# A change to a kernel

A Trainium2 kernel in raw Bass. Each change is traced through the code before it is run; then its result is given, and at the end why.

## The inputs

From the reference program:

~~~python
D_MODEL = 1024
BATCH = 1
SEQ = 512
DEPTH = 2
GRID_W = 64
CTX_LEN = 256
D_MIX = D_MODEL
MLSTM_HEADS = 4
MLSTM_WIDTH = D_MIX // 2
MLSTM_HD = MLSTM_WIDTH // MLSTM_HEADS
MLSTM_CHUNK = 64
SHORT_CONV = 3
N_GATES = 4 * MLSTM_HEADS
FOURIER_HEADS = 4
FOURIER_WIDTH = D_MIX // 4
FOURIER_HD = FOURIER_WIDTH // FOURIER_HEADS
CONV_WIDTH = D_MIX - MLSTM_WIDTH - FOURIER_WIDTH
CONV_K = 31
D_FF = 4 * D_MODEL
Q_OFF = 0
K_OFF = MLSTM_WIDTH
V_OFF = 2 * MLSTM_WIDTH
O_OFF = 3 * MLSTM_WIDTH
G_OFF = 4 * MLSTM_WIDTH
MLSTM_COLS = 4 * MLSTM_WIDTH + N_GATES
F_OFF = MLSTM_COLS
C_OFF = F_OFF + FOURIER_WIDTH
P_IN = C_OFF + 2 * CONV_WIDTH
EPS = 1e-6
POS_BASE = 10000.0
DEPTH_2 = 1
HEAD_DIM = 64
NSA_HEADS = 8
NSA_KV_HEADS = 2
NSA_GROUP = NSA_HEADS // NSA_KV_HEADS
NSA_WIDTH = NSA_HEADS * HEAD_DIM
KV_WIDTH = NSA_KV_HEADS * HEAD_DIM
N_BRANCH = 3
CMP_LEN = 32
CMP_STRIDE = 16
SEL_BLOCK = 64
SEL_TOPK = 16
WINDOW = 512
FORCE_SCORE = 1e4
POOL_WINDOWS = (2, 4, 8, 16)
def setup_inputs(seed=0):
    out = dict(first_inputs(seed))
    for name, value in second_inputs(seed + 1).items():
        if name != "x":
            out[name + "_2"] = value
    return out
def setup_inputs(seed=0):
    import zlib
    import numpy as np
    out = dict(_drawn_inputs(seed))
    spreads = {}
    factors = {'b_conv_ln': 2.997, 'cmp_pos_k_2': 2.774}
    for name, (base, spread) in spreads.items():
        noise = np.random.default_rng([zlib.crc32(name.encode()), seed]).standard_normal(out[name].shape)
        drawn = base * np.exp(spread * noise) if base else spread * noise
        out[name] = __import__('jax').numpy.asarray(drawn.astype(out[name].dtype))
    for name, factor in factors.items():
        out[name] = (out[name] * factor).astype(out[name].dtype)
    return out
~~~

## The kernel

This version passes the check below. Parts that the changes do not touch are left out, as marked.

~~~python
from contextlib import ExitStack
import numpy as np
import concourse.bass as bass
from concourse import mybir
F32 = mybir.dt.float32
F32R = mybir.dt.float32r
I32 = mybir.dt.int32
ALU = mybir.AluOpType
ACT = mybir.ActivationFunctionType
AXX = mybir.AxisListType.X
P = 128
D = 1024
KC = D // P
TX, TC = 512, 256
T = TX + TC
# ... lines 16 to 18 left out
HD = 128
# ... lines 20 to 23 left out
NCMP = (TX - 32) // 16 + 1
SCALE = 64 ** -0.5
UNITS = [("nsa", c, g, tb) for c in range(4) for tb in range(4) for g in range(2)]
UNITS += [("mem", c, g, tb) for c in range(2) for tb in range(4) for g in range(2)]
PAD = CONV_K // 2
BIG = 1e30
TINY = float(np.finfo(np.float32).tiny)
# ... lines 31 to 38 left out
    at, n = {}, 0
# ... lines 40 to 44 left out
        at[name] = n
# ... lines 46 to 57 left out
        part = np.floor(rest * 2.0 ** bits) / 2.0 ** bits
# ... lines 59 to 64 left out
SLOT = 4096
UNIT = KC * P
RAWS, SPLITS = 4, 3
# ... lines 68 to 72 left out
    at, n = {}, 0
    for name, k in CONSTS:
        at[name] = (n, k)
# ... lines 76 to 80 left out
        self.sem, self.made = sem, 0
class Worker:
    def __init__(self, step):
        self.step, self.seen, self.last = step, {}, None
    def up(self, signal=None):
        signal = signal or self.step
        signal.made += 1
        self.last = (signal.sem, signal.made)
        return signal.sem, 1
    def own(self):
        return self.last
    def next(self, signal, n=1):
        self.seen[signal] = self.seen.get(signal, 0) + n
        return signal.sem, self.seen[signal]
def pt_layout():
    at, n = {}, 0
    for d in range(2):
        for s in range(6):
            for group in ((0, 1, 2, 3), (4, 5)):
                for tb in group:
                    if s >= 4 and tb < 4:
                        seen = True
                    elif (s >= 4) != (tb >= 4):
                        seen = False
                    else:
                        seen = tb >= s if d == 0 else tb <= s
# ... lines 107 to 113 left out
def pt_blocks(both):
    out = []
    for s in (4, 5, 0, 1, 2, 3):
        for d in range(2):
            first = 0 if d == 1 or s >= 4 else s
            lo, hi = (0, TX) if s >= 4 else ((s * P, TX) if d == 0 else (0, (s + 1) * P))
            out.append((s, d, lo, hi, 0, pt_at(d, s, first)))
    for j in range(2 if both else 0):
        for d in range(2):
            lo, hi = (j * P, TC) if d == 0 else (0, (j + 1) * P)
            out.append((4 + j, d, lo, hi, TX, pt_at(d, 4 + j, 4 if d == 1 else 4 + j)))
    return out
def build(nc, a):
    with ExitStack() as ctx:
        def sb(name, shape, dt=F32):
            return ctx.enter_context(nc.sbuf_tensor(name, shape, dt))
        def signal(name):
            return Signal(ctx.enter_context(nc.semaphore(name)))
        X = sb("X", [P, KC, T])
# ... lines 133 to 141 left out
        small = sb("small", [P, 96])
        with nc.sbuf_tensor("H", [P, KC * T], F32) as H, nc.sbuf_tensor("R", [P, 21528], F32) as R, \
                nc.sbuf_tensor("ring", [P, SLOTS * SLOT], F32) as ring, nc.sbuf_tensor("tmp", [P, 2 * T], F32) as tmp:
# ... lines 145 to 149 left out
        psum = ctx.enter_context(nc.psum_tensor("psum", [P, 8, 512], F32))
        def part(buf, at, *shape):
            n = int(np.prod(shape))
            v = buf[:, at:at + n]
            if len(shape) == 2:
                return v.rearrange("p (a b) -> p a b", a=shape[0])
            if len(shape) == 3:
                return v.rearrange("p (a b c) -> p a b c", a=shape[0], b=shape[1])
            if len(shape) == 4:
                return v.rearrange("p (a b c d) -> p a b c d", a=shape[0], b=shape[1], c=shape[2])
            return v
        def rounded_part(name, at, *shape):
            first = max(a for n, a in rounded if n == name and a <= at)
            return part(rounded[name, first], at - first, *shape)
        Hc = part(H, 0, KC, T)
        acol2 = part(R, 20760, 72)
        Q = O = part(R, 0, 4, T)
        K = part(R, 3072, 4, T)
        V = part(R, 6144, 6, 4, 129)
        M2 = part(R, 9240, 4, T)
        ROWS = part(R, 12312, 4, T)
        FZ = part(R, 15384, 2, T)
        PT = part(R, 12312, PT_SIZE)
        HS = part(R, 17688, 6, 4, 128)
        UPAD = part(R, 17688, 2, 828)
        CV = part(R, 19344, 2, T)
        FA = part(R, 17688, 6, 2, 2, 128)
# ... lines 177 to 180 left out
        W_HI_R = [rounded_part("ring", at, KC, P) for at in hi_at]
        W_LO_R = [rounded_part("ring", at + UNIT, KC, P) for at in hi_at]
        HID_HI_R = rounded_part("R", 0, KC, T)
        HID_LO, HID_LO_R = part(R, KC * T, KC, T), rounded_part("R", KC * T, KC, T)
        H_HI_R = rounded_part("H", 0, KC, T)
        low_at = [("R", 18456 + k * T) for k in range(4)] + [("tmp", k * T) for k in range(2)]
        low_at += [("ring", SLOT + 2 * SPLITS * UNIT + k * T) for k in range(2)]
        H_LO = [part({"R": R, "tmp": tmp, "ring": ring}[name], at, T) for name, at in low_at]
        H_LO_R = [rounded_part(name, at, T) for name, at in low_at]
        ACC = part(R, 12312, KC, T)
        GR = part(tmp, 0, 2, T)
        Q2, KS, KW = part(R, 0, 4, TX), part(R, 2048, TX), part(R, 2560, TX)
        KRAW, VRAW = part(R, 3072, TX), part(R, 3584, TX)
        VS, VW = part(R, 4096, 4, P), part(R, 4608, 4, P)
        ZN, VP, ZP = part(R, 5120, 4, TX), part(R, 7168, 2, TX), part(R, 8192, 2, TX)
        QM, ZM = part(R, 9216, 2, TX), part(R, 10240, 2, TX)
        MK, MV = part(R, 11264, 2, TC), part(R, 11776, 2, TC)
# ... lines 198 to 209 stand in the diff
            return con[:, at:at + n]
        def col(name, i=0, layer=None, n=1):
            at = COL[name if layer is None else (name, layer)] + i
            return cols[:, at:at + n]
        ident, ones, ones64, rope_turn = (const(n) for n in ("ident", "ones", "ones64", "rope_turn"))
        eps = const("eps")
        pe_step, dve_step, act_step = signal("pe_step"), signal("dve_step"), signal("act_step")
        pe_tile_for = {"dve": signal("pe_tile_for_dve"), "act": signal("pe_tile_for_act")}
        dve_bank_free, act_bank_free = signal("dve_bank_free"), signal("act_bank_free")
        bank_free = {"dve": dve_bank_free, "act": act_bank_free}
        dve_ready_pe, act_ready_pe = signal("dve_ready_for_pe"), signal("act_ready_for_pe")
        dve_ready_act, act_ready_dve = signal("dve_ready_for_act"), signal("act_ready_for_dve")
        dve_ready_sp = signal("dve_ready_for_sp")
        act_ready_pool, pool_ready_pe = signal("act_ready_for_pool"), signal("pool_ready_for_pe")
        raw_loaded = [ctx.enter_context(nc.semaphore(f"raw{i}_loaded")) for i in range(RAWS)]
        pe_norm_sum, act_norm_read = signal("pe_norm_sum"), signal("act_norm_read")
        slot_loaded = [ctx.enter_context(nc.semaphore(f"slot{i}_loaded")) for i in range(SLOTS)]
        s_first = ctx.enter_context(nc.semaphore("vectors_loaded"))
        s_x = ctx.enter_context(nc.semaphore("x_loaded"))
        s_pos = ctx.enter_context(nc.semaphore("grid_loaded"))
        s_rows = ctx.enter_context(nc.semaphore("gate_rows_moved"))
        s_mem = ctx.enter_context(nc.semaphore("mem_loaded"))
        s_tok = ctx.enter_context(nc.semaphore("positions_loaded"))
        s_out = ctx.enter_context(nc.semaphore("out_stored"))
# ... lines 234 to 240 stand in the diff
        units = []
# ... lines 242 to 260 stand in the diff
            return sq if d == 1 else rs
        @block.tensor
        def _(pe):
            w = Worker(pe_step)
            norm_reads = [0]
            def panel(src, kc, width):
                n = len(panels)
                panels.append([src, kc, width, None])
                pe.wait_ge(slot_loaded[n % SLOTS], 16 * (n // SLOTS + 1))
# ... lines 270 to 285 stand in the diff
                    pe.wait_ge(act_norm_read.sem, norm_reads[0])
                pe.wait_ge(*w.next(act_ready_pe))
                for i, (c0, n) in enumerate(streams):
                    mm = pe.matmul(psum[:, 6 + i, 0:n], ones, Hc[:, k, c0:c0 + n], start=k == 0, stop=k == chunks - 1)
                    if k == chunks - 1:
                        mm.then_inc(*w.up(pe_norm_sum))
# ... lines 292 to 295 left out
            def project(wt, chunk, streams, src, order, reader, wait_each=None):
                for i, (c0, n) in enumerate(streams):
                    b = tile(reader)
                    for k in order:
                        if wait_each and i == 0:
                            pe.wait_ge(*w.next(wait_each))
                        mm = pe.matmul(b[:, 0:n], wt[:, k, chunk * P:chunk * P + P], src(k)[:, c0:c0 + n],
                                       start=k == order[0], stop=k == order[-1])
                    mm.then_inc(*w.up(pe_tile_for[reader]))
            def project_split(src, streams, upper, lower, reader, wait_each=None):
                n = len(units)
                pe.wait_ge(*w.next(pool_ready_pe))
                hi, lo = W_HI_R[n % SPLITS], W_LO_R[n % SPLITS]
                for i, (c0, n) in enumerate(streams):
                    b = tile(reader)
                    for k in range(KC):
# ... lines 312 to 314 left out
                        pe.matmul(b[:, 0:n], hi[:, k, :], up, start=k == 0, stop=False)
                        pe.matmul(b[:, 0:n], hi[:, k, :], low, start=False, stop=False)
                        mm = pe.matmul(b[:, 0:n], lo[:, k, :], up, start=False, stop=k == KC - 1)
                    mm.then_inc(*w.up(pe_tile_for[reader]))
# ... lines 319 to 326 left out
            def ada(layer, panels_of):
                for n in panels_of:
                    wt = panel(a["w_ada"][layer, :, n * 512:(n + 1) * 512], KC, 512)
# ... lines 330 to 342 left out
            def layer_program(layer):
# ... lines 344 to 346 left out
                nb = 6 if both else 4
# ... lines 348 to 355 left out
                wt = win("conv")
# ... lines 357 to 359 left out
                wt = win("gates")
# ... lines 361 to 373 left out
                for name, some in (("k", all_streams), ("q", streams)):
                    wt = win(name)
# ... lines 376 to 389 left out
                wt = win("v")
# ... lines 391 to 427 left out
                for hd in range(HEADS):
# ... lines 429 to 449 left out
                    for d in range(2):
                        for g in ((0, 1, 2), (3, 4, 5)) if both else ((0, 1, 2), (3,)):
                            b = tile("dve")
                            for i, tb in enumerate(g):
                                keys = [s for s in (4, 5, 0, 1, 2, 3) if pt_at(d, s, tb) is not None]
# ... lines 455 to 469 left out
                for half in range(2):
                    wt = panel(a["w_out"][layer, :, half * 512:(half + 1) * 512], KC, 512)
# ... lines 472 to 511 left out
            for k in range(KC):
                pe.wait_ge(*w.next(act_ready_pe))
                if k == 0:
                    pe.wait_ge(act_norm_read.sem, norm_reads[0])
                mm = pe.matmul(psum[:, 6, 0:TC], ones, Hc[:, k, 0:TC], start=k == 0, stop=k == KC - 1)
            mm.then_inc(*w.up(pe_norm_sum))
            norm_reads[0] += 1
            pe.wait_ge(*w.next(dve_ready_pe, KC))
            wt = panel(a["w_mem_kv_2"][0], KC, 512)
            for m in range(2):
                project(wt, m, [(0, TC)], lambda k: MEM[:, k, :], list(range(KC)), "act")
            by_token(wt, range(2), 256, 256, lambda k: MEM[:, k, :], "act")
# ... lines 524 to 527 left out
            for i, (c0, n) in enumerate(PANELS2):
                wt = panel(a["w_in_2"][0, :, c0:c0 + n], KC, n)
                for m in range({1: 3, 2: 1}.get(i, 4)):
                    project(wt, m, [X_COLS], h, list(range(KC)), "act", dve_ready_pe if i == m == 0 else None)
                if i == 1:
                    by_token(wt, range(4), 384, 128, h, "act")
                if i == 2:
                    by_token(wt, range(4), 128, 152, h, "act")
                panel_done()
            for i, win in enumerate((KWIN, VWIN)):
                pe.wait_ge(*w.next(dve_ready_pe))
                wt = part(panel_raw(a["w_cmp1"][i], SLOT), 0, 32, P)
                b = tile("act")
                for j in range(32):
                    mm = pe.matmul(b[:, 0:NCMP], wt[:, j, :], win[:, :, j], start=j == 0, stop=j == 31)
                mm.then_inc(*w.up(pe_tile_for["act"]))
                panel_done()
            wt = part(panel_raw(a["w_small"], 512), 0, 4, P)
            pe.wait_ge(*w.next(act_ready_pe))
# ... lines 547 to 553 stand in the diff
                pe.matmul(b[:, 0:TX], wt[:, 2 + c, :], VP[:, c, :], start=True, stop=True).then_inc(*w.up(pe_tile_for["dve"]))
            panel_done()
            for i in range(len(heads) + 1):
                if i < len(heads):
                    pe.wait_ge(*w.next(act_ready_pe))
                    n = heads[i][1]
                    b = tile("act")
                    pe.matmul(b[:, 0:n], ones64, tmp[:, (i % 2) * TX:(i % 2) * TX + n], start=True,
                                        stop=True).then_inc(*w.up(pe_tile_for["act"]))
                if i and heads[i - 1][3]:
                    pe.wait_ge(*w.next(dve_ready_pe))
                    z, n = heads[i - 1][0:2]
# ... lines 566 to 613 stand in the diff
                for m in range(4):
                    project(wt, m, [X_COLS], lambda k: Y[:, k, :], list(range(KC)), "dve")
                panel_done()
        @block.vector
        def _(dve):
            w = Worker(dve_step)
            st = iter(tiles["dve"])
            def tile():
                return psum[:, next(st)]
            def recip_rs(c0, n):
                dve.wait_ge(*w.next(act_ready_dve))
                dve.reciprocal(rs[:, c0:c0 + n], rs[:, c0:c0 + n]).then_inc(*w.up())
            def apply_norm(streams, gslot, dst):
# ... lines 627 to 629 left out
                for k in range(KC):
                    for s, (c0, n) in enumerate(streams):
                        ins = dve.scalar_tensor_tensor(out=dst[:, k, c0:c0 + n], in0=X[:, k, c0:c0 + n],
                                                       scalar=gsc[:, gslot, k, s:s + 1], in1=rs[:, c0:c0 + n],
                                                       op0=ALU.mult, op1=ALU.mult)
                        ins.then_inc(*w.up(dve_ready_act if s == len(streams) - 1 else None))
            def apply_norm_split(streams, layer, gslot, section):
# ... lines 637 to 639 left out
                for k in range(KC + 1):
                    if k < KC:
                        for s, (c0, n) in enumerate(streams):
                            ins = dve.scalar_tensor_tensor(out=H_LO[k][:, c0:c0 + n], in0=X[:, k, c0:c0 + n],
                                                           scalar=gsc[:, gslot, k, s:s + 1], in1=rs[:, c0:c0 + n],
                                                           op0=ALU.mult, op1=ALU.mult)
                            ins.then_inc(*w.up(dve_ready_act if s == len(streams) - 1 else None))
                    if k:
                        dve.wait_ge(*w.next(act_ready_dve))
                        for s, (c0, n) in enumerate(streams):
                            ins = dve.scalar_tensor_tensor(out=H_LO_R[k - 1][:, c0:c0 + n],
# ... lines 651 to 655 left out
            def ada(layer, panels_of):
                for n in panels_of:
                    dve.wait_ge(*w.next(pe_tile_for["dve"]))
                    b = tile()
                    for s in range(2):
                        ins = dve.tensor_tensor(mod[:, layer, 4 * n:4 * n + 4, s],
# ... lines 662 to 685 left out
            def layer_program(layer):
# ... lines 687 to 811 left out
                for hd in range(HEADS):
# ... lines 813 to 839 left out
                    for d in range(2):
                        for g in ((0, 1, 2), (3, 4, 5)) if both else ((0, 1, 2), (3,)):
# ... lines 842 to 854 left out
                            for i, tb in enumerate(g):
                                if d == 0:
                                    ins = dve.tensor_scalar(HS[:, tb, hd, :], bv[:, i, 0:128], den[:, i:i + 1], None,
                                                            ALU.mult)
                                else:
                                    ins = dve.scalar_tensor_tensor(out=HS[:, tb, hd, :], in0=bv[:, i, 0:128],
# ... lines 861 to 910 left out
                for q in range(QUARTERS):
                    for k in range(KC):
                        hi, low = HID_HI_R[:, k, 0:tn], HID_LO[:, k, 0:tn]
# ... lines 914 to 932 left out
            dve.memset(small[:, :], 0.0).then_inc(*w.up())
# ... lines 934 to 936 left out
            for k in range(KC):
                dve.tensor_tensor(X[:, k, 0:TX], X[:, k, 0:TX], Hc[:, k, 0:TX], ALU.add).then_inc(*w.up())
            dve.wait_ge(*w.own())
            dve.sem_inc(*w.up(dve_ready_act))
# ... lines 941 to 945 left out
            dve.sem_inc(*w.up(dve_ready_sp))
            recip_rs(0, TC)
            dve.wait_ge(*w.own())
            for k in range(KC):
                dve.scalar_tensor_tensor(out=MEM[:, k, :], in0=MEM[:, k, :], scalar=col("g_mem_2", k),
                                               in1=rs[:, 0:TC], op0=ALU.mult, op1=ALU.mult).then_inc(*w.up(dve_ready_pe))
            dve.wait_ge(*w.own())
            dve.sem_inc(*w.up(dve_ready_act))
            dve.wait_ge(s_tok, 16)
            kk = POOLT[:, 0, :]
            dve.tensor_scalar(SIN, COS.bitcast(I32), const("rope_freq"), None, ALU.mult).then_inc(*w.up())
            dve.wait_ge(*w.own())
            dve.tensor_scalar(kk, SIN, 1.0 / TWO_PI, ROUND, ALU.mult, ALU.add).then_inc(*w.up())
            dve.wait_ge(*w.own())
            dve.tensor_scalar(kk, kk, ROUND, None, ALU.subtract).then_inc(*w.up())
            for c in TWO_PI_PARTS:
                dve.wait_ge(*w.own())
                dve.scalar_tensor_tensor(out=SIN, in0=kk, scalar=-c, in1=SIN, op0=ALU.mult, op1=ALU.add).then_inc(*w.up())
            dve.wait_ge(*w.own())
            dve.tensor_scalar(SIN, SIN, PI_BELOW, -PI_BELOW, ALU.min, ALU.max).then_inc(*w.up(dve_ready_act))
            dve.wait_ge(*w.next(act_ready_dve))
# ... lines 967 to 974 stand in the diff
                dve.scalar_tensor_tensor(out=Hc[:, k, 0:TX], in0=X[:, k, 0:TX], scalar=col("g_norm_2", k),
                                               in1=rs[:, 0:TX], op0=ALU.mult, op1=ALU.mult).then_inc(*w.up(dve_ready_pe))
            dve.wait_ge(*w.next(act_ready_dve))
            for raw, win, pos in ((KRAW, KWIN, "cmp_pos_k_2"), (VRAW, VWIN, "cmp_pos_v_2")):
                for part_ in range(2):
                    src = raw[:, 16 * part_:16 * part_ + 16 * NCMP].rearrange("p (n j) -> p n j", j=16)
                    dve.tensor_tensor(win[:, :, 16 * part_:16 * part_ + 16], src,
                                            col(pos, 16 * part_, n=16).unsqueeze(1).to_broadcast([P, NCMP, 16]),
                                            ALU.add).then_inc(*w.up())
                dve.wait_ge(*w.own())
                dve.sem_inc(*w.up(dve_ready_pe))
            dve.wait_ge(*w.next(act_ready_dve))
            for c in range(2):
                cur, lo = VP[:, c, :], 0
                where = {0: cur}
                for i, sh in enumerate((1, 2) if c == 0 else (1, 2, 4, 8)):
                    if sh == (2, 8)[c]:
                        where[0], lo = cur, 64
                    nxt = POOLT[:, i % 2, :]
                    dve.wait_ge(*w.own())
                    dve.tensor_tensor(nxt[lo:, sh:TX], cur[lo:, sh:TX], cur[lo:, 0:TX - sh], ALU.add).then_inc(*w.up())
                    dve.tensor_copy(nxt[lo:, 0:sh], cur[lo:, 0:sh]).then_inc(*w.up())
                    cur = nxt
                for lo, res in ((0, where[0]), (64, cur)):
                    r = res[lo:lo + 64, :]
                    dve.wait_ge(*w.own())
                    dve.tensor_tensor(r[:, 0:16], r[:, 0:16], const("pool_first")[lo:lo + 64, 16 * c:16 * c + 16],
                                            ALU.mult).then_inc(*w.up())
                    dve.wait_ge(*w.own())
                    vp = VP[lo:lo + 64, c, :]
                    dve.scalar_tensor_tensor(out=vp, in0=r, scalar=const("pool_inv")[lo:lo + 64, c:c + 1],
                                                   in1=vp, op0=ALU.mult, op1=ALU.subtract).then_inc(*w.up())
                dve.wait_ge(*w.own())
                dve.sem_inc(*w.up(dve_ready_pe))
            for c in range(2):
                dve.wait_ge(*w.next(pe_tile_for["dve"]))
                b = tile()
                dve.scalar_tensor_tensor(out=Y[:, 4 + c, :], in0=b[:, 0:TX], scalar=col("pool_scale_2", c),
                                              in1=ZP[:, c, :], op0=ALU.mult, op1=ALU.mult).then_inc(*w.up(dve_bank_free))
            for i in range(len(heads) + 1):
                if i < len(heads):
                    z, n, gain, _ = heads[i]
                    r = (rs, sq)[i % 2][:, 0:n]
                    dve.wait_ge(*w.next(act_ready_dve))
                    dve.reciprocal(r, r).then_inc(*w.up())
                    dve.wait_ge(*w.own())
                    dve.scalar_tensor_tensor(out=z, in0=z, scalar=col(gain), in1=r, op0=ALU.mult, op1=ALU.mult).then_inc(*w.up())
                    dve.wait_ge(*w.own())
                    dve.sem_inc(*w.up(dve_ready_act))
                    if heads[i][3]:
                        dve.wait_ge(*w.own())
                        dve.sem_inc(*w.up(dve_ready_pe))
                if i and heads[i - 1][3]:
                    z, n, _, sl = heads[i - 1]
                    dve.wait_ge(*w.next(pe_tile_for["dve"]))
                    b = tile()
                    t0, t1 = POOLT[:, 0, 0:n], POOLT[:, 1, 0:n]
                    dve.wait_ge(*w.own())
                    dve.tensor_tensor(t0, z, COS[:, sl], ALU.mult).then_inc(*w.up())
                    dve.tensor_tensor(t1, b[:, 0:n], SIN[:, sl], ALU.mult).then_inc(*w.up(dve_bank_free))
                    dve.wait_ge(*w.own())
# ... lines 1036 to 1082 stand in the diff
                z, k = (ZN, c) if kind == "nsa" else (ZM, 6 + c)
                dve.wait_ge(*w.next(pe_tile_for["dve"]))
# ... lines 1085 to 1098 stand in the diff
                dve.wait_ge(*w.next(pe_tile_for["dve"]))
                b = tile()
                dve.tensor_tensor(X[:, k, 0:TX], b[:, 0:TX], X[:, k, 0:TX], ALU.add).then_inc(*w.up(dve_bank_free))
            dve.wait_ge(*w.own())
            dve.sem_inc(*w.up(dve_ready_sp))
        @block.scalar
        def _(act):
            w = Worker(act_step)
            st = iter(tiles["act"])
            def tile():
                return psum[:, next(st)]
            def squares(src, streams, each=False):
                n = sum(q[1] for q in streams)
                for k in range(KC):
                    if each:
                        act.wait_ge(*w.next(dve_ready_act))
# ... lines 1115 to 1119 left out
            def roots(streams, count):
                for i, (c0, n) in enumerate(streams):
                    act.wait_ge(*w.next(pe_norm_sum))
                    act.activation(rs[:, c0:c0 + n], psum[:, 6 + i, 0:n], ACT.Sqrt, scale=1.0 / count,
                                   bias=eps).then_inc(*w.up(act_norm_read))
                    act.wait_ge(*w.own())
                    act.sem_inc(*w.up(act_ready_dve))
            def ada(panels_of):
                for n in panels_of:
                    act.wait_ge(*w.next(pe_tile_for["act"]))
                    b = tile()
                    act.copy(adarow[:, n % 2, :], b[:, :]).then_inc(*w.up(act_bank_free))
# ... lines 1132 to 1139 left out
            def uppers(streams, layer, section):
                for k in range(KC):
                    act.wait_ge(*w.next(dve_ready_act))
                    for s, (c0, n) in enumerate(streams):
                        m = mod[:, layer, section * 8 + k, s:s + 1]
                        ins = act.activation(H_HI_R[:, k, c0:c0 + n], H_LO[k][:, c0:c0 + n], ACT.Identity,
                                             bias=m)
# ... lines 1147 to 1152 left out
            def layer_program(layer):
# ... lines 1154 to 1184 left out
                act.activation(ROWS[0:4, 1:4:2, :], ROWS[0:4, 1:4:2, :], ACT.Exp,
                               scale=-1.0).then_inc(*w.up(act_ready_dve))
# ... lines 1187 to 1197 left out
                for k in range(2):
                    act.wait_ge(*w.next(dve_ready_act))
                    act.activation(M2[:, 2 + k, 0:tn], M2[:, 2 + k, 0:tn], ACT.Silu,
                                   scale=col("g_conv_ln", k, layer), bias=col("b_conv_ln", k, layer)).then_inc(*w.up())
# ... lines 1202 to 1214 left out
                for hd in range(HEADS):
# ... lines 1216 to 1224 left out
                    for s, d, lo, hi, t0, at in pt_blocks(both):
                        wv = PT[:, at:at + hi - lo]
                        if t0 == 0 and s >= 4:
                            act.activation(wv, g_rows(d)[:, lo:hi], ACT.Exp, scale=-1.0,
                                           bias=av[:, s, d, hd:hd + 1]).then_inc(*w.up(act_ready_dve))
# ... lines 1230 to 1238 left out
                nb = 6 if both else 4
# ... lines 1240 to 1249 left out
                first = mlp_after[layer][1]
# ... lines 1251 to 1301 left out
            def into(dst, func=ACT.Copy, n=TX):
                act.wait_ge(*w.next(pe_tile_for["act"]))
                b = tile()
                act.activation(dst, b[:, 0:n], func).then_inc(*w.up(act_bank_free))
            for c in range(4):
                into(Q2[:, c, :])
            for dst in (KRAW, VRAW, KS):
                into(dst)
            act.wait_ge(*w.own())
            act.sem_inc(*w.up(act_ready_dve))
            for i in range(4):
                into(VS[:, i, :], n=P)
            into(KW)
            for i in range(4):
                act.wait_ge(*w.next(pe_tile_for["act"]))
                b = tile()
                act.copy(VW[:, i, :], b[:, 0:P]).then_inc(*w.up())
                act.activation(GATE[:, i, :], b[:, P:P + 24], ACT.Sigmoid).then_inc(*w.up(act_bank_free))
# ... lines 1320 to 1324 left out
            act.sem_inc(*w.up(act_ready_dve))
# ... lines 1326 to 1329 left out
            for c in range(2):
                into(ZM[:, c, :], ACT.Silu)
            for dst in (HIDK, HIDV):
                into(dst, ACT.Gelu_apprx_tanh, NCMP)
            act.wait_ge(*w.own())
            act.sem_inc(*w.up(act_ready_pe))
# ... lines 1336 to 1342 stand in the diff
                act.activation(tmp[:, (i % 2) * TX:(i % 2) * TX + n], z, ACT.Square).then_inc(*w.up(act_ready_pe))
            head_square(0)
            for i in range(len(heads)):
                if i + 1 < len(heads):
                    head_square(i + 1)
                if i >= 2:
                    act.wait_ge(*w.next(dve_ready_act))
                n = heads[i][1]
                act.wait_ge(*w.next(pe_tile_for["act"]))
                b = tile()
                act.activation((rs, sq)[i % 2][:, 0:n], b[:, 0:n], ACT.Sqrt, bias=eps).then_inc(*w.up(act_bank_free))
# ... lines 1354 to 1384 stand in the diff
            for n in range(len(units)):
                pool.wait_ge(*w.next(act_ready_pool))
                pool.tensor_tensor(W_LO_R[n % SPLITS], RAW[n % RAWS], W_HI_R[n % SPLITS].bitcast(F32),
                                   ALU.subtract).then_inc(*w.up(pool_ready_pe))
        @block.sync
        def _(sp):
# ... lines 1391 to 1397 left out
            def load(n):
                src, kc, width, _ = panels[n]
# ... lines 1400 to 1407 left out
            def load_unit(n):
                if n >= RAWS:
                    sp.wait_ge(pool_ready_pe.sem, n - RAWS + 1)
                sp.dma_start(RAW[n % RAWS], units[n][0].rearrange("(k p) n -> p k n", p=P)).then_inc(raw_loaded[n % RAWS], 16)
            n = 0
            for layer in range(LAYERS):
# ... lines 1414 to 1420 left out
                stop, first = mlp_after[layer]
# ... lines 1422 to 1437 left out
def constants():
# ... lines 1439 to 1441 left out
        at, n = CONST[name]
# ... lines 1443 to 1447 left out
    turn = np.zeros((P, P))
# ... lines 1449 to 1462 left out
    hide = np.zeros((P, 4 * NCMP))
    for tb in range(4):
# ... lines 1465 to 1483 left out
def grid():
    rows = TX // 64
# ... lines 1486 to 1561 left out
~~~

## The check

Each version is built for the chip and then run in the instruction-level simulator with its race detector on. The run must end, and the outputs must be finite and agree with the reference within bounds. A version can fail by a data race, a semaphore race, a deadlock, NaN or inf, wrong values, a read of memory that it has not written, or a refusal by the build. The simulator fills memory that was never written with NaN and refuses most reads of bytes that still belong to an earlier tile.

## Change 1, to the kernel above

~~~diff
--- before.py
+++ after.py
@@ -198,12 +198,14 @@
         MEM = part(R, 12288, KC, TC)
         KWIN, VWIN = part(R, 14336, NCMP, 32), part(R, 15360, NCMP, 32)
         COS, SIN = part(R, 16384, TX), part(R, 16896, TX)
-        PROB = part(R, 17408, 2, 1152)
+        PROB = part(R, 17408, 2, 2, TX)
         GATE = part(R, 19712, 4, 24)
-        KCMP, VCMP = part(R, 19808, NCMP), part(R, 19840, P)
+        KCMP = part(R, 19808, NCMP)
         HIDK, HIDV = part(R, 19968, NCMP), part(R, 20000, NCMP)
         POOLT = part(R, 20032, 2, TX)
-        PROBT = part(R, 12288, 2, 9, P)
+        PROBT = part(R, 12288, 2, 8, P)
+        VCMP, DIAG = part(R, 14336, 4, P), part(R, 15360, 2, 2, P)
+        CMP, CMPT = part(H, 4096, 2, 4, 4, 32), part(H, 5120, 8, P)
         Y = part(H, 0, KC, TX)
         def const(name):
             at, n = CONST[name]
@@ -234,7 +236,6 @@
         panels = []
         marks = {}
         tiles = {"dve": [], "act": []}
-        shared = []
         frees = {"dve": 0, "act": 0}
         bank_turn = [(b, None, 0) for b in range(6)]
         rows_after = {}
@@ -242,19 +243,14 @@
         mlp_after = {}
         memory_after = []
         block = ctx.enter_context(nc.Block())
-        def prob_blocks(u):
+        def keys_seen(u):
             kind, _, _, tb = UNITS[u]
-            if kind == "mem":
-                return [P, 2 * P]
-            n = tb + 1
-            return [0] + [P * (1 + i) for i in range(2 * n)]
+            return (TC, 1) if kind == "mem" else ((tb + 1) * P, 2)
         heads = [(MK[:, c, :], TC, "g_k_mem_2", None) for c in range(2)]
         heads += [(Q2[:, c, :], TX, "g_q_nsa_2", slice(0, TX)) for c in range(4)]
         heads += [(KS, TX, "g_k_slc_2", slice(0, TX)), (KW, TX, "g_k_win_2", slice(0, TX))]
         heads += [(QM[:, c, :], TX, "g_q_mem_2", None) for c in range(2)]
         heads += [(KCMP, NCMP, "g_k_cmp_2", slice(31, TX, 16))]
-        def prob_at(u, j, n):
-            return P if UNITS[u][0] == "mem" else (0, P, P + n)[j]
         def Hs_gate(s, n):
             return rs[:, 0:n] if s == 0 else rs[:, TX:TX + n]
         def g_rows(d):
@@ -270,16 +266,14 @@
                 return part(ring, n % SLOTS * SLOT, kc, width)
             def panel_done():
                 panels[-1][3] = w.last
-            def tile(reader, last=None):
+            def tile(reader, last=None, turn=bank_turn):
                 last = last or reader
-                n, who, count = bank_turn.pop(0)
+                n, who, count = turn.pop(0)
                 if who:
                     pe.wait_ge(bank_free[who].sem, count)
                 tiles[reader].append(n)
-                if last != reader:
-                    shared.append(n)
                 frees[last] += 1
-                bank_turn.append((n, last, frees[last]))
+                turn.append((n, last, frees[last]))
                 return psum[:, n]
             def norm_step(k, streams, chunks):
                 if k == 0 and norm_reads[0]:
@@ -547,7 +541,9 @@
             b = tile("act")
             pe.matmul(b[:, 0:NCMP], wt[:, 0, :], HIDK, start=True, stop=True).then_inc(*w.up(pe_tile_for["act"]))
             b = tile("act")
-            pe.matmul(b[0:NCMP, 0:P], HIDV, wt[:, 1, :], start=True, stop=True).then_inc(*w.up(pe_tile_for["act"]))
+            for i in range(4):
+                mm = pe.matmul(b[32 * i:32 * i + NCMP, 0:P], HIDV, wt[:, 1, :], start=True, stop=True)
+            mm.then_inc(*w.up(pe_tile_for["act"]))
             for c in range(2):
                 pe.wait_ge(*w.next(dve_ready_pe))
                 b = tile("dve")
@@ -566,48 +562,70 @@
                     b = tile("dve")
                     pe.matmul(b[:, 0:n], rope_turn, z, start=True, stop=True).then_inc(*w.up(pe_tile_for["dve"]))
             pe.wait_ge(act_norm_read.sem, norm_reads[0])
-            bank_turn[:0] = [(6, None, 0), (7, None, 0)]
+            for _, who, count in bank_turn:
+                if who:
+                    pe.wait_ge(bank_free[who].sem, count)
+            pairs, turned_banks = [(0, None, 0), (2, None, 0)], [(4, None, 0), (5, None, 0)]
+            result_banks = [(6, None, 0), (7, None, 0)]
             def scores(u):
                 kind, c, g, tb = UNITS[u]
                 lo, hi = 64 * g, 64 * g + 64
+                n, _ = keys_seen(u)
                 if kind == "mem":
                     q, keys = QM[lo:hi, c, tb * P:tb * P + P], [MK[lo:hi, c, :]]
                 else:
-                    n = (tb + 1) * P
-                    q, keys = Q2[lo:hi, c, tb * P:tb * P + P], [KCMP[lo:hi, :], KS[lo:hi, 0:n], KW[lo:hi, 0:n]]
-                for k in keys:
-                    b = tile("dve", "act")
-                    pe.matmul(b[:, 0:k.shape[1]], q, k, start=True, stop=True).then_inc(*w.up(pe_tile_for["dve"]))
+                    q, keys = Q2[lo:hi, c, tb * P:tb * P + P], [KS[lo:hi, 0:n], KW[lo:hi, 0:n]]
+                tile("dve", "act", pairs)
+                first = tiles["dve"][-1]
+                for j, k in enumerate(keys):
+                    mm = pe.matmul(psum[:, first + j, 0:n], q, k, start=True, stop=True)
+                mm.then_inc(*w.up(pe_tile_for["dve"]))
             def turn(u):
                 pe.wait_ge(*w.next(dve_ready_pe))
-                blocks = prob_blocks(u)
-                for i in range(0, len(blocks), 4):
-                    b = tile("act")
-                    for j, at in enumerate(blocks[i:i + 4]):
-                        mm = pe.transpose(b[:, j * P:j * P + P], PROB[:, u % 2, at:at + P], ident)
+                n, branches = keys_seen(u)
+                for j in range(branches):
+                    b = tile("act", turn=turned_banks)
+                    for i in range(n // P):
+                        mm = pe.matmul(b[:, i * P:i * P + P], PROB[:, u % 2, j, i * P:i * P + P], DIAG[:, u % 2, j, :],
+                                       start=True, stop=True)
                     mm.then_inc(*w.up(pe_tile_for["act"]))
             def values(u):
                 pe.wait_ge(*w.next(act_ready_pe))
                 kind, c, g, tb = UNITS[u]
                 lo, hi = 64 * g, 64 * g + 64
                 if kind == "mem":
-                    v = [MV[:, i, (2 * c + g) * 64:(2 * c + g) * 64 + 64] for i in range(2)]
+                    v = [(MV[:, i, (2 * c + g) * 64:(2 * c + g) * 64 + 64], PROBT[:, u % 2, i, :]) for i in range(2)]
                 else:
-                    v = [VCMP[:, lo:hi]] + [VS[:, i, lo:hi] for i in range(tb + 1)]
-                    v += [VW[:, i, lo:hi] for i in range(tb + 1)]
-                b = tile("dve")
-                for i, vi in enumerate(v):
-                    mm = pe.matmul(b[lo:hi, 0:P], vi, PROBT[:, u % 2, i, :], start=i == 0, stop=i == len(v) - 1)
+                    v = [(VCMP[:, tb, lo:hi], CMPT[:, 4 * g + c, :])]
+                    v += [(VS[:, i, lo:hi], PROBT[:, u % 2, i, :]) for i in range(tb + 1)]
+                    v += [(VW[:, i, lo:hi], PROBT[:, u % 2, 4 + i, :]) for i in range(tb + 1)]
+                b = tile("dve", turn=result_banks)
+                for i, (vi, probs) in enumerate(v):
+                    mm = pe.matmul(b[lo:hi, 0:P], vi, probs, start=i == 0, stop=i == len(v) - 1)
                 mm.then_inc(*w.up(pe_tile_for["dve"]))
             pe.wait_ge(*w.next(dve_ready_pe))
-            scores(0)
-            for u in range(len(UNITS)):
-                if u + 1 < len(UNITS):
-                    scores(u + 1)
-                if u:
-                    values(u - 1)
-                turn(u)
-            values(len(UNITS) - 1)
+            for g in range(2):
+                b = tile("dve", turn=result_banks)
+                for c in range(4):
+                    for tb in range(4):
+                        o = 32 * (4 * c + tb)
+                        mm = pe.matmul(b[:, o:o + NCMP], Q2[64 * g:64 * g + 64, c, tb * P:tb * P + P],
+                                       KCMP[64 * g:64 * g + 64, :], start=True, stop=True)
+                mm.then_inc(*w.up(pe_tile_for["dve"]))
+            pe.wait_ge(*w.next(dve_ready_pe))
+            for g in range(2):
+                b = tile("act", turn=turned_banks)
+                for c in range(4):
+                    mm = pe.transpose(b[:, c * P:c * P + P], CMP[:, g, c, :, :].rearrange("p t n -> p (t n)"), ident)
+                mm.then_inc(*w.up(pe_tile_for["act"]))
+            for u in range(len(UNITS) + 3):
+                if u < len(UNITS):
+                    scores(u)
+                if 0 <= u - 2 < len(UNITS):
+                    turn(u - 2)
+                if 0 <= u - 3:
+                    values(u - 3)
+            bank_turn[:] = pairs + turned_banks + result_banks
             pe.wait_ge(*w.next(dve_ready_pe))
             for half in range(2):
                 wt = panel(a["w_out_2"][0, :, half * 512:(half + 1) * 512], KC, 512)
@@ -967,8 +985,6 @@
             dve.tensor_tensor(COS, COS, COS, ALU.mult).then_inc(*w.up())
             dve.wait_ge(*w.own())
             dve.tensor_scalar(COS, COS, -2.0, 1.0, ALU.mult, ALU.add).then_inc(*w.up())
-            dve.memset(VCMP, 0.0).then_inc(*w.up())
-            dve.memset(PROB[:, :, 0:P], 0.0).then_inc(*w.up())
             recip_rs(*X_COLS)
             dve.wait_ge(*w.own())
             for k in range(KC):
@@ -1036,47 +1052,70 @@
                     dve.tensor_tensor(z, t0, t1, ALU.add).then_inc(*w.up())
             dve.wait_ge(*w.own())
             dve.sem_inc(*w.up(dve_ready_pe))
-            def parts_of(u):
+            top = small[:, 32:64].rearrange("p (g c t) -> p g c t", g=2, c=4)
+            total = small[:, 64:96].rearrange("p (g c t) -> p g c t", g=2, c=4)
+            gates = GATE.rearrange("p t (g c j) -> p g c t j", g=2, c=4)
+            hidden = const("cmp_hide")[:, 0:4 * NCMP].rearrange("p (t n) -> p t n", t=4)
+            dve.memset(CMP.rearrange("p g c t n -> p (g c t n)"), 0.0).then_inc(*w.up())
+            dve.wait_ge(*w.own())
+            for g in range(2):
+                dve.wait_ge(*w.next(pe_tile_for["dve"]))
+                b = tile().rearrange("p (c t n) -> p c t n", c=4, t=4)
+                for c in range(4):
+                    ins = dve.tensor_tensor(CMP[:, g, c, :, 0:NCMP], b[:, c, :, 0:NCMP], hidden, ALU.add)
+                    if c < 3:
+                        ins.then_inc(*w.up())
+                ins.then_inc(*w.up(dve_bank_free))
+            seen = CMP.rearrange("p g c t n -> p (g c t) n")[:, :, 0:NCMP]
+            dve.wait_ge(*w.own())
+            dve.tensor_reduce(small[:, 32:64], seen, AXX, ALU.max).then_inc(*w.up())
+            dve.wait_ge(*w.own())
+            dve.tensor_scalar(small[:, 32:64], small[:, 32:64], -BIG / 10, None, ALU.max).then_inc(*w.up())
+            dve.wait_ge(*w.own())
+            dve.tensor_tensor(seen, seen, small[:, 32:64].unsqueeze(2).to_broadcast([P, 32, NCMP]),
+                              ALU.subtract).then_inc(*w.up(dve_ready_act))
+            dve.wait_ge(*w.next(act_ready_dve))
+            dve.tensor_reduce(small[:, 64:96], seen, AXX, ALU.add).then_inc(*w.up())
+            dve.wait_ge(*w.own())
+            dve.tensor_scalar(small[:, 64:96], small[:, 64:96], TINY, None, ALU.max).then_inc(*w.up())
+            dve.wait_ge(*w.own())
+            dve.reciprocal(small[:, 64:96], small[:, 64:96]).then_inc(*w.up())
+            dve.wait_ge(*w.own())
+            for g in range(2):
+                dve.tensor_tensor(total[:, g], total[:, g], gates[:, g, :, :, 0], ALU.mult).then_inc(*w.up())
+            dve.wait_ge(*w.own())
+            dve.tensor_tensor(seen, seen, small[:, 64:96].unsqueeze(2).to_broadcast([P, 32, NCMP]),
+                              ALU.mult).then_inc(*w.up(dve_ready_pe))
+            def highest(u):
+                n, branches = keys_seen(u)
+                o = 16 * (u % 2)
+                dve.wait_ge(*w.next(pe_tile_for["dve"]))
+                first = next(st)
+                if branches == 2:
+                    for j in range(2):
+                        b = psum[:, first + j, n - P:n]
+                        dve.tensor_tensor(b, b, const("hide_s_gt_t"), ALU.add).then_inc(*w.up())
+                    dve.wait_ge(*w.own())
+                dve.tensor_reduce(small[:, o:o + branches], psum[:, first:first + branches, 0:n], AXX,
+                                  ALU.max).then_inc(*w.up())
+                dve.wait_ge(*w.own())
+                dve.tensor_scalar(small[:, o + 4:o + 4 + branches], small[:, o:o + branches], -SCALE, None,
+                                  ALU.mult).then_inc(*w.up(dve_ready_act))
+            def over_sums(u):
                 kind, c, g, tb = UNITS[u]
-                if kind == "mem":
-                    return [(TC, 0, None)]
-                n = (tb + 1) * P
-                return [(NCMP, 0, const("cmp_hide")[:, tb * NCMP:(tb + 1) * NCMP]), (n, tb * P, const("hide_s_gt_t")),
-                        (n, tb * P, const("hide_s_gt_t"))]
-            def highest(u):
-                o = 16 * (u % 2)
-                ps = parts_of(u)
-                for j, (n, h0, hide) in enumerate(ps):
-                    dve.wait_ge(*w.next(pe_tile_for["dve"]))
-                    b = tile()
-                    if hide is not None:
-                        m = hide.shape[1]
-                        dve.tensor_tensor(b[:, h0:h0 + m], b[:, h0:h0 + m], hide, ALU.add).then_inc(*w.up())
-                        dve.wait_ge(*w.own())
-                    dve.tensor_reduce(small[:, o + j:o + j + 1], b[:, 0:n], AXX, ALU.max).then_inc(*w.up())
-                dve.wait_ge(*w.own())
-                dve.tensor_scalar(small[:, o + 4:o + 4 + len(ps)], small[:, o:o + len(ps)], -BIG / 10, -SCALE,
-                                        ALU.max, ALU.mult).then_inc(*w.up(dve_ready_act))
-            def normalise(u):
-                kind, c, g, tb = UNITS[u]
+                n, branches = keys_seen(u)
                 o = 16 * (u % 2) + 8
-                ps = parts_of(u)
                 dve.wait_ge(*w.next(act_ready_dve))
-                den = small[:, o:o + len(ps)]
-                dve.tensor_scalar(den, den, TINY, None, ALU.max).then_inc(*w.up())
-                dve.wait_ge(*w.own())
+                den = small[:, o:o + branches]
                 dve.reciprocal(den, den).then_inc(*w.up())
                 dve.wait_ge(*w.own())
                 if kind == "nsa":
                     hd = 4 * g + c
-                    dve.tensor_tensor(den, den, GATE[:, tb, 3 * hd:3 * hd + 3], ALU.mult).then_inc(*w.up())
+                    dve.tensor_tensor(den, den, GATE[:, tb, 3 * hd + 1:3 * hd + 3], ALU.mult).then_inc(*w.up())
                     dve.wait_ge(*w.own())
-                for j, (n, _, _) in enumerate(ps):
-                    at = prob_at(u, j, n)
-                    pr = PROB[:, u % 2, at:at + n]
-                    dve.tensor_scalar(pr, pr, den[:, j:j + 1], None, ALU.mult).then_inc(*w.up())
-                dve.wait_ge(*w.own())
-                dve.sem_inc(*w.up(dve_ready_pe))
+                for j in range(branches):
+                    dve.tensor_scalar(DIAG[:, u % 2, j, :], ident, den[:, j:j + 1], None,
+                                      ALU.mult).then_inc(*w.up(dve_ready_pe if j == branches - 1 else None))
             def gated(u):
                 kind, c, g, tb = UNITS[u]
                 lo, hi = 64 * g, 64 * g + 64
@@ -1085,14 +1124,13 @@
                 b = tile()
                 dve.tensor_tensor(Y[lo:hi, k, tb * P:tb * P + P], b[lo:hi, 0:P], z[lo:hi, c, tb * P:tb * P + P],
                                        ALU.mult).then_inc(*w.up(dve_bank_free))
-            highest(0)
-            for u in range(len(UNITS)):
-                normalise(u)
-                if u + 1 < len(UNITS):
-                    highest(u + 1)
-                if u:
-                    gated(u - 1)
-            gated(len(UNITS) - 1)
+            for u in range(len(UNITS) + 3):
+                if u < len(UNITS):
+                    highest(u)
+                if 0 <= u - 1 < len(UNITS):
+                    over_sums(u - 1)
+                if 0 <= u - 3:
+                    gated(u - 3)
             dve.wait_ge(*w.own())
             dve.sem_inc(*w.up(dve_ready_pe))
             for k in range(KC):
@@ -1336,7 +1374,15 @@
             into(KCMP, n=NCMP)
             act.wait_ge(*w.next(pe_tile_for["act"]))
             b = tile()
-            act.copy(VCMP[0:NCMP, :], b[0:NCMP, 0:P]).then_inc(*w.up(act_bank_free))
+            act.activation(VCMP, ident.unsqueeze(1).to_broadcast([P, 4, P]), ACT.Copy,
+                           scale=0.0).then_inc(*w.up())
+            act.wait_ge(*w.own())
+            for i in range(4):
+                rows = slice(32 * i, 32 * i + NCMP)
+                ins = act.copy(VCMP[rows, i, :], b[rows, 0:P])
+                if i < 3:
+                    ins.then_inc(*w.up())
+            ins.then_inc(*w.up(act_bank_free))
             act.wait_ge(*w.own())
             def head_square(i):
                 z, n = heads[i][0:2]
@@ -1354,31 +1400,38 @@
                 act.wait_ge(*w.own())
                 act.sem_inc(*w.up(act_ready_dve))
             act.wait_ge(*w.next(dve_ready_act, 2))
-            banks = iter(shared)
+            act.wait_ge(*w.next(dve_ready_act))
+            seen = CMP.rearrange("p g c t n -> p (g c t) n")[:, :, 0:NCMP]
+            act.activation(seen, seen, ACT.Exp, scale=SCALE).then_inc(*w.up(act_ready_dve))
+            for g in range(2):
+                act.wait_ge(*w.next(pe_tile_for["act"]))
+                b = tile()
+                act.copy(CMPT[:, 4 * g:4 * g + 4, :], b[:, :].rearrange("p (c t) -> p c t", c=4)).then_inc(*w.up(act_bank_free))
             def exps(u):
+                n, branches = keys_seen(u)
                 o = 16 * (u % 2)
-                kind, c, g, tb = UNITS[u]
                 act.wait_ge(*w.next(dve_ready_act))
-                for j, n in enumerate([TC] if kind == "mem" else [NCMP, (tb + 1) * P, (tb + 1) * P]):
-                    at = prob_at(u, j, n)
-                    act.activation(PROB[:, u % 2, at:at + n], psum[:, next(banks), 0:n], ACT.Exp, scale=SCALE,
-                                        bias=small[:, o + 4 + j:o + 5 + j], accum_out=small[:, o + 8 + j:o + 9 + j]).then_inc(*w.up(act_bank_free))
+                first = (0, 2)[u % 2]
+                for j in range(branches):
+                    act.activation(PROB[:, u % 2, j, 0:n], psum[:, first + j, 0:n], ACT.Exp, scale=SCALE,
+                                   bias=small[:, o + 4 + j:o + 5 + j],
+                                   accum_out=small[:, o + 8 + j:o + 9 + j]).then_inc(*w.up(act_bank_free if j == branches - 1 else None))
                 act.wait_ge(*w.own())
                 act.sem_inc(*w.up(act_ready_dve))
             def turned(u):
-                nb = len(prob_blocks(u))
-                for i in range(0, nb, 4):
-                    m = min(4, nb - i)
+                n, branches = keys_seen(u)
+                for j in range(branches):
                     act.wait_ge(*w.next(pe_tile_for["act"]))
                     b = tile()
-                    act.copy(PROBT[:, u % 2, i:i + m, :], b[:, 0:m * P].rearrange("p (i t) -> p i t", t=P)).then_inc(*w.up(act_bank_free))
+                    act.copy(PROBT[:, u % 2, 4 * j:4 * j + n // P, :],
+                             b[:, 0:n].rearrange("p (i t) -> p i t", t=P)).then_inc(*w.up(act_bank_free))
                 act.wait_ge(*w.own())
                 act.sem_inc(*w.up(act_ready_pe))
-            exps(0)
-            for u in range(len(UNITS)):
-                if u + 1 < len(UNITS):
-                    exps(u + 1)
-                turned(u)
+            for u in range(len(UNITS) + 2):
+                if 0 <= u - 2:
+                    turned(u - 2)
+                if u < len(UNITS):
+                    exps(u)
         @block.gpsimd
         def _(pool):
             w = Worker(None)
~~~

### Trace

1. Hunks in order.
 - Layout: PROB becomes [2,2,512] at R 17408; PROBT [2,8,128] at 12288; VCMP [4,128] at 14336; DIAG [2,2,128] at 15360; CMP and CMPT in H at 4096 and 5120.
 - `shared` and `prob_blocks` go; `keys_seen` arrives.
 - `tile` takes a `turn` list.
 - The VCMP product runs four times, at partitions 0, 32, 64, 96.
 - PE attention: banks split into `pairs` (0-1, 2-3), `turned_banks` (4, 5), `result_banks` (6, 7); the pipeline becomes scores(u), turn(u-2), values(u-3); compressed scores are done up front.
 - DVE: two memsets go; the compressed softmax, `highest` and `over_sums` are rewritten, and `gated` is called for u-3.
 - ACT: VCMP fill, compressed exp, CMPT copies, `exps`, `turned`; order turned(u-2), exps(u).

2. Spaces. PROB ends at 17408+2048 = 19456, below GATE at 19712. PROBT ends at 14336, where VCMP starts; VCMP ends at 14848 and DIAG at 15872, below COS at 16384. Y is 8*512 = 4096 long, so CMP occupies 4096-5120 and CMPT 5120-6144 of H, exactly the tail of Hc (8*768 = 6144). No overlap among live views.

3. Are the old tenants finished? VCMP overlays KWIN (14336 to 15328). ACT fills it after `act.wait_ge(*w.next(pe_tile_for["act"]))` for the HIDV product, issued after both window products; matmuls complete in program order, so KWIN has been read. DIAG overlays VWIN and is written much later. CMP overlays Hc, whose projections fed the tiles that DVE has already consumed through the heads.

4. Is every VCMP byte written? `scale=0.0` on ident writes zero everywhere; `act.wait_ge(*w.own())` precedes the four row copies of 31 rows each. The four matmuls start at column tiles 0, 32, 64, 96, each with `start=True` in its own quadrant, so none clears another's bits. Unwritten rows 31, 63, ... of the bank are not read.

5. Compressed branch. CMP is zeroed, own-waited, then columns 0:31 receive scores plus mask. Max, clamp, subtract, ACT exp after `dve_ready_act`, sum, reciprocal and gate each have a wait between them. Column 31 stays 0. The transpose gives partition 32*tb+n, matching VCMP rows; VCMP[:, tb] is zero outside its block. A fully hidden row has exp 0 and sum clamped to TINY, so stays finite. CMPT index 4*g+c matches.

6. PROB, DIAG and PROBT reuse. exps(u) rewrites PROB[u%2] after turned(u-2), which waited for turn(u-2) on PE: closed. DIAG[u%2] is rewritten in over_sums(u) after exps(u)'s increment, which follows that same wait. PROBT[u%2] is rewritten by turned(u), which waits for turn(u), issued after values(u-2): closed by PE order. `small` is reused by highest(u) after over_sums(u-2) has waited for exps(u-2): closed.

7. DVE tile order. PE appends scores(u) then values(u-3); DVE consumes highest(u) then gated(u-3). These agree, and `dve_bank_free` comes only from gated here, in order.

8. ACT bank counts. Is the number in `turn.append((n, last, frees[last]))` the increment that really frees the bank? PE counts scores(u) first, then turn(u-2). ACT executes `turned(u - 2)` first, then `exps(u)`. The orders differ, so the expected value for a pair is too low from u = 2 on.

9. First trips, with base N. exps(0) = N+1 and exps(1) = N+2 agree. At u=2 PE books scores(2) as N+3 and turn(0) as N+4 and N+5; ACT gives turned(0) N+3, N+4 and exps(2) N+5. scores(4) will wait only for N+3. However, turn(1) at iteration 3 takes banks 4 and 5 and its second tile waits for N+5, which is exps(2). PE therefore cannot reach scores(4) too soon. With two branches the wrong count is covered by this second wait. No cycle arises: exps(2) needs only highest(2) and turned(0), both issued earlier.

10. The memory units, 32 to 47, have one branch, so turn takes one bank. Let N be the total after iteration 31.
 - Iteration 32: PE books scores(32) N+1, turn(30) N+2 (bank 4), N+3 (bank 5). ACT: turned(30) N+1, N+2; exps(32) N+3.
 - Iteration 33: PE books scores(33) N+4 (pair 2), turn(31) N+5, N+6. ACT: turned(31) N+4, N+5; exps(33) N+6.
 - Iteration 34: turn(32) takes only bank 4 and waits for N+5.
 - Iteration 35: scores(35) takes pair 2 and waits for N+4, the first copy of turned(31). exps(33) finishes at N+6.

11. Does another wait order exps(33) before scores(35)? Between them PE waits in turn(32) for `dve_ready_pe` from over_sums(32), which needs exps(32) only and comes after highest(33); in values(31) for `act_ready_pe` from turned(31), which ACT issues before exps(33); and in values(31) for a result bank freed by gated(29). None depends on exps(33). So PE may write `psum[:, 2, 0:256]` while ACT still reads bank 2 for exps(33).

12. Does it repeat? For u = 34, scores(34) is booked N+7, while ACT gives turned(32) N+7 and exps(34) N+8. scores(36) waits for N+7; turn(33) takes bank 5 and waits for N+6. Again exps(34) is unordered. The same holds through u = 45. The schedule also makes overlap likely: values(u-2) is released just before ACT starts exps(u), and scores(u+2) follows it directly.

13. Is it a semaphore race instead? `act_bank_free` is raised by ACT alone, in its own order; the wait is met deterministically by an increment for the wrong bank. The unordered pair is a PE write against an ACT read of one PSUM bank. The Trainium skill's PSUM page says the chip does not arbitrate such accesses and raises a collision error.

14. Weighing. Layout, masks, the compressed branch and SBUF reuse hold, and the 32 two-branch units are covered by accident. The miscounted `act_bank_free` leaves scores(35) unordered against exps(33), and the later memory units likewise. Wrong probabilities could follow, but the detector should report the access conflict first. Forecast: a data race on a PSUM bank.

Verdict before the run: it fails with a data race (chance of passing: 5 in 100).

### Result

The version failed with a data race.

~~~text
PsumBankConflict: PSUM bank conflict (core 0): PE WRITE(psum) and the earlier Activation READ(psum) both use PSUM bank 2, partitions 0-31, and nothing orders them: the earlier instruction is Activation instruction #812 and engine PE is only synchronized with Activation instructions through #811.
Prior Instruction I-14336 : ACT Activation wait:S[dve_ready_for_act]>=217 out=[dt.float32@R_set+18432:[[21528, 128], [1, 256]], dt.float32@small_set+24:[[96, 128], [1, 1]]] in=[dt.float32@psum_set+1024:[[4096, 128], [1, 256]], dt.float32@small_set+20:[[96, 128], [1, 1]], 0.125, 0] func=ActivationFunctionType.Exp  update:S[act_bank_free]++1
Current Instruction I-8406 :  PE Matmult wait:S[act_bank_free]>=335 out=[dt.float32@psum_set+1024:[[4096, 128], [1, 256]]] in=[dt.float32@R_set+1389056:[[21528, 64], [1, 256]], dt.float32@R_set+1387136:[[21528, 64], [1, 128]]] start_tensor_calc=True stop_tensor_calc=True tile_size=(64, 128) tile_position=(64, 0)  update:S[pe_tile_for_dve]++1
~~~

## Trying a fix

Steps 8 to 12 found this: PE's `act_bank_free>=335` before scores(35) belongs to `turned`, while Activation #812, exps(33) reading bank 2, frees later. PE must book `turn(u - 2)` before `scores(u)`, as ACT executes them; reversing ACT would let `exps(u)` overwrite PROB before its turn.

~~~diff
--- before.py
+++ after.py
@@ -620,8 +620,8 @@
                 mm.then_inc(*w.up(pe_tile_for["act"]))
             for u in range(len(UNITS) + 3):
+                if 0 <= u - 2 < len(UNITS):
+                    turn(u - 2)
                 if u < len(UNITS):
                     scores(u)
-                if 0 <= u - 2 < len(UNITS):
-                    turn(u - 2)
                 if 0 <= u - 3:
                     values(u - 3)
~~~

Booking then matches ACT's increments in every iteration, so scores(35) waits for exps(33) itself. `turn(u - 2)` needs only over_sums(u-2), whose scores were issued two iterations earlier, so no cycle forms. DVE tile order stays scores(u), values(u-3), and values(u-2) still precedes turn(u), which protects PROBT. The final bank counts become exact too. The remaining risk is a fault in the unrun tail or in the values. Chance of passing: 91 in 100.

The patched version passed the check.

The run confirms that `turn(u - 2)` before `scores(u)` orders each pair's reuse and leaves no cycle and correct values; the patched version was not run on a chip. The try's "needs only over_sums(u-2)" left out a wait: `turn(u - 2)` also waits for ACT's earlier copies out of banks 4 and 5. Those copies, and what ACT runs before them, need nothing that PE issues later, so they close no cycle either. The patch cures the fault without a new semaphore. It gives up one overlap: `scores(u)` can no longer be issued before PE's waits in `turn(u - 2)`, for over_sums(u-2) and the turned banks. The same move corrects the pair counts handed on to `bank_turn`.

## Why change 1 failed

A booked count proves by itself that a bank is free only when it is no lower than the number of the increment that really frees the bank. `frees[last] += 1` in `tile` numbers the reads in PE's order, while ACT raises the single `act_bank_free` for both kinds of read in its own order. Matching orders make every count exact. Where they differ, a count that is too high still covers its read, and one that is too low needs another wait that does.

Before the change, ACT ran `exps(u + 1)` before `turned(u)`, which matched PE's scores(u+1), turn(u).

A chip is exposed too: the Trainium skill's PSUM page says such accesses are not arbitrated, raise `PSUM_COLLISION` and corrupt reads (not run).

The trace in hindsight. Steps 8 to 11 decided it: the two booking orders, the N+4 against N+6 count, and the search for another order. With the printed wait equal to N+4, N is 331.

Step 3 is false in "the tiles that DVE has already consumed": the projections from the normalised x use reader "act", so ACT drains them. The source function `h` is in left-out lines, so that step partly rests on them.

Recounting step 9 confirms that bank 5's wait for N+5 covers exps(2). Step 12's range also holds: exps(33) through exps(45) are uncovered, while exps(32) is covered by turn(31)'s wait for N+3. The failing run settles that no other wait ordered scores(35), and the patched version's pass shows no second fault behind it that this check finds.

To carry over. When a change reorders the instructions that raise a shared counting semaphore, or the code that books its counts, recount which increment each booked value really is. Repeat the count where the trip's shape changes, here from two branches to one, since another bank's wait can cover the error until then.
